# A change to a kernel

A Trainium2 kernel in raw Bass. Each change is traced through the code before it is run; then its result is given, and at the end why.

## The inputs

From the reference program:

~~~python
D_MODEL = 1024
BATCH = 1
SEQ = 512
DEPTH = 2
GRID_W = 64
CTX_LEN = 256
N_MIXERS = 2
HEAD_DIM = 64
N_Q_HEADS = D_MODEL // HEAD_DIM
N_KV_HEADS = N_Q_HEADS // 4
GQA_GROUP = N_Q_HEADS // N_KV_HEADS
Q_DIM = N_Q_HEADS * HEAD_DIM
KV_DIM = N_KV_HEADS * HEAD_DIM
WINDOW = 128
ATTN_BLOCK = 128
ROPE_THETA = 10000.0
ROPE_AXIS_DIM = HEAD_DIM // 2
CONV_WIDTH = 3
D_FF_DENSE = 2816
N_EXPERTS = 8
TOP_K = 2
D_FF_EXPERT = 3584
MOE_BLOCK = 128
LN_EPS = 1e-5
MASK_VALUE = -1e30
DEEPNORM_ALPHA = (2 * DEPTH) ** 0.25
DEEPNORM_BETA = (8 * DEPTH) ** -0.25
N_ATTN_LAYERS = (DEPTH + N_MIXERS - 1) // N_MIXERS
N_CONV_LAYERS = DEPTH // N_MIXERS
N_DENSE_LAYERS = (DEPTH + 1) // 2
N_MOE_LAYERS = DEPTH // 2
kernel_name = 'hybrid_window_gqa_shortconv_moe_dit'
_drawn_inputs = setup_inputs
def setup_inputs(seed: int = 0) -> dict:
    key = jax.random.key(seed)
    ks = jax.random.split(key, 22)
    D = D_MODEL
    def nrm(k, shape, scale):
        return jax.random.normal(k, shape, jnp.float32) * scale
    return {
        'x': nrm(ks[0], (BATCH, SEQ, D), 1.0),
        'c': nrm(ks[1], (BATCH, D), 1.0),
        'ctx': nrm(ks[2], (BATCH, CTX_LEN, D), 1.0),
        'c_ctx': nrm(ks[3], (D,), 1.0),
        'w_mod': nrm(ks[4], (DEPTH, D, 6 * D), 0.5 * D ** -0.5),
        'b_mod': nrm(ks[5], (DEPTH, 6 * D), 0.01),
        'ln_g': 1.0 + nrm(ks[6], (DEPTH, 2, D), 0.02),
        'ln_b': nrm(ks[7], (DEPTH, 2, D), 0.02),
        'attn_w_qkv': nrm(ks[8], (N_ATTN_LAYERS, D, Q_DIM + 2 * KV_DIM), D ** -0.5),
        'attn_w_o': nrm(ks[9], (N_ATTN_LAYERS, Q_DIM, D), Q_DIM ** -0.5 * DEEPNORM_BETA),
        'attn_sink': nrm(ks[10], (N_ATTN_LAYERS, N_Q_HEADS), 0.5),
        'conv_w_in': nrm(ks[11], (N_CONV_LAYERS, D, 3 * D), D ** -0.5),
        'conv_w': nrm(ks[12], (N_CONV_LAYERS, CONV_WIDTH, D), CONV_WIDTH ** -0.5),
        'conv_w_out': nrm(ks[13], (N_CONV_LAYERS, D, D), D ** -0.5 * DEEPNORM_BETA),
        'ffn_w1': nrm(ks[14], (N_DENSE_LAYERS, D, D_FF_DENSE), D ** -0.5),
        'ffn_w3': nrm(ks[15], (N_DENSE_LAYERS, D, D_FF_DENSE), D ** -0.5),
        'ffn_w2': nrm(ks[16], (N_DENSE_LAYERS, D_FF_DENSE, D), D_FF_DENSE ** -0.5 * DEEPNORM_BETA),
        'moe_router': nrm(ks[17], (N_MOE_LAYERS, D, N_EXPERTS), D ** -0.5),
        'moe_w1': nrm(ks[18], (N_MOE_LAYERS, N_EXPERTS, D, D_FF_EXPERT), D ** -0.5),
        'moe_w3': nrm(ks[19], (N_MOE_LAYERS, N_EXPERTS, D, D_FF_EXPERT), D ** -0.5),
        'moe_w2': nrm(ks[20], (N_MOE_LAYERS, N_EXPERTS, D_FF_EXPERT, D), D_FF_EXPERT ** -0.5 * DEEPNORM_BETA),
    }
def setup_inputs(seed=0):
    import zlib
    import numpy as np
    out = dict(_drawn_inputs(seed))
    spreads = {}
    factors = {'ctx': 6.689, 'c_ctx': 3.238, 'b_mod': 6.411, 'attn_sink': 64.0}
    for name, (base, spread) in spreads.items():
        noise = np.random.default_rng([zlib.crc32(name.encode()), seed]).standard_normal(out[name].shape)
        drawn = base * np.exp(spread * noise) if base else spread * noise
        out[name] = __import__('jax').numpy.asarray(drawn.astype(out[name].dtype))
    for name, factor in factors.items():
        out[name] = (out[name] * factor).astype(out[name].dtype)
    return out
~~~

## The kernel

This version passes the check below. Parts that the changes do not touch are left out, as marked.

~~~python
from contextlib import ExitStack, contextmanager
import concourse.bass as bass
from concourse import mybir
F32 = mybir.dt.float32
F32R = mybir.dt.float32r
I32 = mybir.dt.int32
U32 = mybir.dt.uint32
ALU = mybir.AluOpType
ACT = mybir.ActivationFunctionType
AX = mybir.AxisListType
P = 128
D = 1024
KD = D // P
T = 512
CTX = 256
HD = 64
NH = 16
NKV = 4
FF = 2816
NE = 8
FE = 3584
UNIT = 2048
BLK = 128
NBLK = T // BLK
WIN = 3 * BLK
NKEY = CTX + WIN
FF_PARTS = (8, 6, 8)
GROUPS = FE // 512
# ... lines 29 to 34 stand in the diff
SCALE = HD ** -0.5
MASKED = -1e30
DOWN6 = ([0, 1], [2, 3, 4], [5, 6, 7])
NPAIR = NBLK * NH // 2
# ... lines 39 to 50 left out
MOD_A = 8
MOD_E = 12
MOD_B = 4
N_MODB = 7
MOD_AT = {"dn0": 0, "up1": 1, "dn1": 2, "up2": 3, "up2b": 4, "co": 5}
SM = {}
# ... lines 57 to 59 left out
    SM[_n] = (_o, _o + _w)
# ... lines 61 to 63 left out
N_RC = 272
class Turns:
    def __init__(self):
        self.at, self.levels = {}, []
    def n(self, key):
        v = self.at.get(key, 0) + 1
        self.at[key] = v
        for i, per in self.levels:
            if per.get(key):
                v = i * per[key] + v
        return v
    def skip(self, key, k):
        self.at[key] = self.at.get(key, 0) + k
# ... lines 77 to 80 left out
    def loop(self, eng, count, per, start=0):
        before = dict(self.at)
# ... lines 83 to 91 left out
def program(nc, small, xT_in, ctxT_in, rope, maskin, rconst, lnrow, w_mod, w_pre, w_moe, out):
    with ExitStack() as ctx:
        def sem(name):
            return ctx.enter_context(nc.semaphore(name))
        base = 16512
        limit = 229344
        cur = [base]
        def put(name, shape, dt, at=None):
            size = 4
            for s in shape[1:]:
                size *= s
            off = cur[0] if at is None else at
            t = nc.alloc_sbuf_tensor_at(name, shape, dt, offset=off)
            if at is None:
                cur[0] += size
                assert cur[0] <= limit, (name, cur[0])
            else:
# ... lines 109 to 114 stand in the diff
        LO = [put(f"lo{i}", [P, UNIT], F32R) for i in range(3)]
        o_xz = cur[0]
        XZ = put("xz", [P, KD, T], F32)
        o_ah = cur[0]
# ... lines 119 to 125 stand in the diff
        SILC = put("silc", [P, KD, 2], F32)
        IDR = put("idr", [P, P], F32R)
        NRM = put("nrm", [P, NH], F32)
        NM = put("nm", [P, NH], F32)
# ... lines 130 to 134 left out
        cur[0] = (cur[0] + 63) // 64 * 64
        r2 = cur[0]
# ... lines 137 to 174 left out
        XTH = put("xth", [P, KD, CAP], F32R, o_xz)
        XTL = put("xtl", [P, KD, CAP], F32R, o_xz + 8192)
        XR = put("xr", [P, 4, D], F32, r2)
        RAW += [put(f"raw{i}", [P, UNIT], F32, r2 + 16384 + 8192 * (i - 4)) for i in (4, 5)]
        XG = put("xg", [P, 2, D], F32, r2 + 32768)
        HH = put("hh", [P, 2, CAP], F32R, r2 + 40960)
        HL = put("hl", [P, 2, CAP], F32R, r2 + 43008)
        SE = put("se", [P, 2, CAP], F32, r2 + 45056)
        HE = put("he", [P, 2, CAP], F32, r2 + 47104)
# ... lines 184 to 189 left out
        RT = put("rt", [P, N_RC], F32, r2 + 45088)
# ... lines 191 to 207 left out
        OH = put("oh", [P, 2, 4, NE], F32, o + 1504)
        MM = put("mm", [P, 4, NE], F32, o + 1760)
        DD = put("dd", [P, 4, 4], F32, o + 1888)
        PB = put("pb", [P, 4, NE], F32, o + 1952)
        PT1 = put("pt1", [P, 4, NE], F32, o + 2080)
        DF = put("df", [P, 2, 4], F32, o + 2208)
# ... lines 214 to 219 stand in the diff
        GA = put("ga", [P, 2, 4], F32, o + 32)
        RI = put("ri", [P, 16], I32, o + 64)
        assert o + 128 <= limit
        LNR = put("lnr", [P, 2, D], F32, base)
        G2R = put("g2r", [P, D], F32, base + 8192)
        DG = put("dg", [P, KD, P], F32, base + 12288)
        YG = [[put(f"yg{i}{c}", [P, D], F32, base + 16384 + 8192 * i + 4096 * c) for c in range(2)] for i in range(4)]
        ZF = [put(f"zf{i}", [P, D], F32, base + 49152 + 4096 * i) for i in range(4)]
        JUNK = [put(f"junk{i}", [P, D], F32, base + 65536 + 8704 * i) for i in range(2)]
        DGA = put("dga", [P, 8, P], F32, base + 69632)
        ST = put("st", [P, 2, 4], F32, base + 73728)
        STV = put("stv", [P, 4], F32, base + 73760)
        STR = put("str", [P, 4], F32, base + 73792)
# ... lines 233 to 239 stand in the diff
        raw_used = [sem(f"raw_used{i}") for i in range(6)]
        hi_ready = [sem(f"hi_ready{i}") for i in range(6)]
        unit_done = [sem(f"unit_done{i}") for i in range(3)]
        pair_free = [sem(f"pair_free{i}") for i in range(3)]
# ... lines 244 to 261 left out
            "first_half_done", "part_done", "rstd_ready", "shift_ready", "norm_rows", "u_ready", "xn_ready", "t_ready"))
        sg_ready, f_ready, fh_ready, fl_ready = map(sem, ("silu_ready", "f_ready", "fh_ready", "fl_ready"))
        cs_ready, yc_ready = sem("cs_ready"), sem("yc_ready")
        mask_ready, pos_full, gate_in, gate_exp = map(sem, ("choice_ready", "pos_full", "gate_in", "gate_exp"))
# ... lines 266 to 272 stand in the diff
        se_ready, he_ready, hh_ready, hl_ready = map(sem, ("se_ready", "he_ready", "hh_ready", "hl_ready"))
        up_done = [sem("up_first_done"), sem("up_second_done")]
        y_full, ys_a, ys_b, ys_free, y_out = map(sem, ("y_full", "ys_a", "ys_b", "ys_free", "y_out"))
# ... lines 276 to 284 left out
        ident = sm("ident")
        mean_w = sm("mean")
        bmod = sm("bmod").rearrange("p (v t) -> p v t", v=2)
# ... lines 288 to 302 left out
        def ring_per(svs):
            per = {}
            for r in svs:
# ... lines 306 to 312 stand in the diff
                 5: LO5[:].rearrange("p (k n) -> p k n", k=KD)}
        RAW_TURN = {("raw", r): 1 for r in range(6)}
        XT_ORDER = (0, 1, 3, 2)
# ... lines 316 to 354 left out
        def attention_act(act, first_done):
            act.preload_act_table(ACT.Exp)
            for s in range(1, NPAIR + 4):
                p = s - 2
                if 0 <= p < NPAIR:
# ... lines 360 to 362 left out
                    act.activation(PTS[p % 2][:, 0:4, :], turned(0, 4), ACT.Copy).then_inc(pta_ready, 1)
# ... lines 364 to 376 left out
                if q % 2 and q >= 3 and (q - 3) // 2 < NPAIR // 2:
# ... lines 378 to 380 left out
                    act.activation(RROW[t % 2][:], rows_view(), ACT.Copy).then_inc(rrow_ready, 1)
                if s % 2 and s >= 5:
                    t = (s - 5) // 2
                    act.wait_ge(nt_ready, t + 1)
                    act.activation(AH[batch_at(t)], NT[t % 2][:], ACT.Copy).then_inc(oh_ready, 1)
        def attention_dve(dve, tn, late):
# ... lines 387 to 389 left out
            for s in range(NPAIR + 4):
# ... lines 391 to 397 left out
                if s % 2 == 0 and s >= 4 and s // 2 - 2 < NPAIR // 2:
# ... lines 399 to 402 left out
                    dve.tensor_tensor(NT[t % 2][:], out2, RROW[t % 2][:], ALU.mult).then_inc(nt_ready, 1)
# ... lines 404 to 427 left out
        def attention_pe(pe, second_done):
# ... lines 429 to 431 left out
            def scores(s):
# ... lines 433 to 435 left out
                first, last = win[0] * BLK, (win[-1] + 1) * BLK
                def part(f, c, n, keys):
                    rows_ = slice(HD * f, HD * f + HD)
# ... lines 439 to 466 left out
            def row_sums(t):
                pe.wait_ge(rs_ready, t + 1)
                for q in range(2):
                    for f in range(2):
                        h = batch_cols(t).start + 2 * q + f
                        ins = pe.matmul(PSF[HD * f:HD * f + HD, ROWS_AT + q * BLK:ROWS_AT + (q + 1) * BLK],
                                        RS[:, h:h + 1].to_broadcast([P, HD]), ident, start=True, stop=True,
                                        skip_group_check=True, tile_position=(0, HD * f))
# ... lines 475 to 482 left out
            def values(p, chunks):
                b, kp, n = p // 8, p % 8 // 4, n_keys(p)
                for c in chunks:
                    for f in range(2):
# ... lines 487 to 489 left out
                        ins = pe.matmul(PS[HD * f:HD * f + HD, 7, (p % 2) * BLK:(p % 2 + 1) * BLK], v,
                                        PTS[p % 2][:, n * f + c, :], start=(c == 0), stop=(c == n - 1),
                                        skip_group_check=True, tile_position=(0, HD * f))
# ... lines 493 to 531 left out
        def _(sp):
            t = Turns()
            sp.dma_start(SMALL[:], small).then_inc(small_in, 16)
            def load(slot, src):
                sp.wait_ge(raw_used[slot], t.n(("raw", slot)))
                sp.dma_start(RAW[slot][:], src).then_inc(raw_loaded[slot], 16)
# ... lines 538 to 540 left out
            sp.dma_start(CX[:], ctxT_in).then_inc(cxin, 16)
            sp.dma_start(XZ[:], xT_in).then_inc(xin, 16)
            sp.dma_start(MASKF[:], maskin[:, 1, :]).then_inc(mask_in, 16)
            load(1, w_pre[1])
            sp.dma_start(COS[:], rope[:, 0:T]).then_inc(rope_in, 16)
            sp.dma_start(SIN[:], rope[:, T:2 * T]).then_inc(rope_in, 16)
# ... lines 547 to 552 left out
            for name, count, svs in PLAN[2:]:
# ... lines 554 to 559 left out
                else:
                    for j, r in enumerate(svs):
                        load(r, w_pre[u0 + j])
                u0 += count * units
            t.skip(("raw", 3), 1)
            def unit(i):
                return w_moe[bass.ds(i, 1), :, :].rearrange("o p n -> (o p) n") if not isinstance(i, int) else w_moe[i]
# ... lines 567 to 585 stand in the diff
            n_over = sp.value_load(RI[0:1, 11:12], min_val=0, max_val=MAX_OVER)
            with sp.If(n_over > 0):
                with t.loop(sp, n_over, times(RAW_TURN, GROUPS)) as x:
                    e = sp.value_load(RI[0:1, bass.ds(x + 8, 1)], min_val=0, max_val=NE - 1)
                    first_units(e * (6 * GROUPS), (0, 1, 2, 3, 4))
                    with t.loop(sp, GROUPS - 1, RAW_TURN) as g:
                        next_units(e * (6 * GROUPS) + g * 6)
                    load(WHERE[5][0], unit(e * (6 * GROUPS) + (6 * GROUPS - 1)))
            sp.wait_ge(raw_used[WHERE[5][0]], n_over * GROUPS + last_used)
            sp.dma_start(LNR[:], lnrow.rearrange("p (a n) -> p a n", a=2)).then_inc(lnr_in, 16)
            outv = out[0].rearrange("(t p) d -> t p d", p=P)
            for i in range(4):
                sp.wait_ge(out_ready, i + 1)
                sp.dma_start(outv[i], ZF[i][:]).then_inc(out_done, 16)
            sp.wait_ge(out_done, 64)
        @block.gpsimd
        def _(pool):
# ... lines 603 to 605 left out
            with pool.Fori(0, N_ROWS // P) as a:
                pool.dma_start(xg_d[bass.ds(a * P, P), :].rearrange("p (b n) -> p b n", b=2), zeros).then_inc(zeroed, 16)
            with pool.Fori(NE * CAP // P, N_ROWS // P) as a:
                pool.dma_start(yg_d[bass.ds(a * P, P), :].rearrange("p (b n) -> p b n", b=2), zeros).then_inc(zeroed, 16)
            pool.wait_ge(zeroed, ALL_ZEROED)
            pool.wait_ge(ol_ready, 4 * NBLK)
            pool.dma_start(RT[:], rconst).then_inc(rc_in, 16)
# ... lines 613 to 618 left out
            pool.wait_ge(raw_used[3], 1 + 2 + MOD_E // 2)
# ... lines 620 to 622 left out
            for u in range(n_units):
                n, slot = u // MOD_B, u % (2 * MOD_B)
# ... lines 625 to 628 left out
                pool.tensor_tensor(w, w, silc, ALU.mult).then_inc(pool_step, 1)
# ... lines 630 to 634 left out
                pool.tensor_tensor(MSB[:, slot:slot + 1, :], w[:, 0:1, :], w[:, 1:2, :], ALU.add).then_inc(pool_step, 1)
# ... lines 636 to 638 left out
                pool.sem_inc(mod_sums, 1)
            pool.sem_inc(raw_used[3], 1)
            pool.wait_ge(dest_ready, 1)
            for i in range(4):
                pool.wait_ge(ht_ready, i + 1)
                for c in range(2):
                    pool.indirect_dma_start(xg_d[:, :], bass.IndirectOffsetOnAxis(ap=DI[:, c, i:i + 1], axis=0),
                                            HT[:, i, :], None).then_inc(scattered, 16)
            pool.wait_ge(scattered, 16 * 8)
# ... lines 648 to 659 stand in the diff
            with pool.Fori(0, NE - 1) as e:
# ... lines 661 to 678 stand in the diff
            t = Turns()
            def full_split(r, h):
                act.wait_ge(raw_loaded[r], t.n(("raw", r)) * 16)
                act.wait_ge(unit_done[h], t.n(("hs", h)))
                act.activation(HI[h][:], RAW[r][:], ACT.Copy).then_inc(hi_ready[h], 1)
            def done(h):
                act.wait_ge(unit_done[h], t.n(("ud", h)) + 1)
            for s in raw_used:
                act.sem_inc(s, 1)
# ... lines 688 to 693 stand in the diff
            act.sem_inc(ys_a, 1)
            act.wait_ge(small_in, 16)
            act.activation(SILC[:].rearrange("p k v -> p (k v)"), sm("cc"), ACT.Silu)
            act.wait_ge(silp_zero, 1)
            act.activation(SILP[:, :, 0:2], sm("cc").rearrange("p (k v) -> p k v", v=2), ACT.Silu).then_inc(silc_ready, 1)
            act.activation(IDR[:], ident, ACT.Copy).then_inc(idr_ready, 1)
            def mod_row(p):
                act.wait_ge(raw_used[2 * (p % 2) + 1], 2 + p // 2)
                act.activation(MP[p][:], PS[:, p, :], ACT.Copy).then_inc(mrow_ready, 1)
# ... lines 703 to 707 left out
            def mod_part(e):
                act.wait_ge(raw_used[3], 4 + e)
                act.wait_ge(mod_full, 1)
                act.activation(MP[e][:], PS[:, 6, :], ACT.Copy).then_inc(mrow_ready, 1)
# ... lines 712 to 725 left out
            for k in range(KD):
                act.activation(XZ[:, k, :], XZ[:, k, :], ACT.Copy, scale=ALPHA).then_inc(alpha_done, 1)
# ... lines 728 to 730 left out
            act.activation(MASK[:], MASKF[:], ACT.Copy).then_inc(idr_ready, 1)
# ... lines 732 to 737 left out
            def modulated(stage, h, k):
# ... lines 739 to 745 left out
                act.activation(AH[:, k, at], TMP[k % 2][:, at], ACT.Copy).then_inc(ah_ready, 1)
# ... lines 747 to 766 left out
            def high(j):
                r, h = WHERE[j]
                act.wait_ge(raw_loaded[r], t.n(("raw", r)) * 16)
                act.activation(HI_OF[j], raw8(r), ACT.Copy).then_inc(hi_ready[h], 1)
            def gated_tile(b, n, at):
                act.activation(SG[b][:], PS[:, 2 * b, :], ACT.Silu).then_inc(sg_ready, 1)
                act.wait_ge(f_ready, n)
                act.activation(FH[:, at, :].rearrange("p o n -> p (o n)"), TMP[b][:], ACT.Copy).then_inc(fh_ready, 1)
            fl = {"n": 0, "part": 0}
            for name, count, svs in PLAN:
# ... lines 777 to 802 left out
                if name == "conv":
                    def gate_tiles():
                        act.activation(CS[:], PS[:, 0:2, :], ACT.Copy).then_inc(cs_ready, 1)
                    def conv_tiles(i, at):
                        act.wait_ge(yc_ready, i + 1)
                        act.activation(FH[:, at, :], TM2[:], ACT.Copy).then_inc(fh_ready, 1)
# ... lines 809 to 839 left out
                for j, h in enumerate(svs):
# ... lines 841 to 856 left out
                    if name == "kv" and j == 0:
                        act.activation(KC[:].rearrange("p a n -> p (a n)"), PS[:, 2, :], ACT.Copy).then_inc(kv_ready, 1)
                        mod_part(0)
                    if name == "kv" and j == 1:
                        act.activation(VC[:].rearrange("p a n -> p (a n)"), PS[:, 3, :], ACT.Copy).then_inc(kv_ready, 1)
                        act.wait_ge(kv_ready, 2)
                        act.sem_inc(pair_free[1], 1)
                        act.activation(V[:].rearrange("p (b a) n -> p b (a n)", b=2), PS[:, 4:6, :],
                                       ACT.Copy).then_inc(kv_ready, 1)
                        act.wait_ge(kv_ready, 3)
                        act.sem_inc(pair_free[2], 1)
# ... lines 868 to 882 left out
            act.wait_ge(routed, 1)
            act.wait_ge(unit_done[2], t.n(("hs", 2)))
            act.preload_act_table(ACT.Silu)
            def silu(q):
                act.wait_ge(up_done[q], t.n(("up", q)))
# ... lines 888 to 898 stand in the diff
                act.wait_ge(ys_free, r)
                act.activation(YS[:, 0, :].rearrange("p (b n) -> p b n", b=2), PS[:, 4:6, :], ACT.Copy).then_inc(ys_a, 1)
            def group(upto=None):
                silu(0)
                high(0)
                hidden(0)
# ... lines 905 to 917 left out
            def last_group(r):
# ... lines 919 to 922 left out
                hidden(1)
                result(r)
            turn = dict(RAW_TURN)
            turn.update({("up", 0): 1, ("up", 1): 1, "ht": 2})
            turn_e = times(turn, GROUPS)
# ... lines 928 to 933 stand in the diff
                with t.loop(act, GROUPS - 1, turn):
                    group()
                group(e + 1)
            with t.loop(act, GROUPS - 1, turn):
# ... lines 938 to 956 left out
            act.activation(G2R[:].rearrange("p (b n) -> p b n", b=2), PS[:, 0:2, :], ACT.Copy).then_inc(g2_ready, 1)
            for i in range(4):
                act.wait_ge(zf_ready, i + 1)
                act.activation(JUNK[0][:], ZF[i][:], ACT.Copy, scale=1.0 / D, accum_out=ST[:, 0, i:i + 1]).then_inc(st_ready, 1)
                act.activation(JUNK[1][:], ZF[i][:], ACT.Square, scale=D ** -0.5, accum_out=ST[:, 1, i:i + 1]).then_inc(st_ready, 1)
# ... lines 962 to 964 left out
        def _(dve):
            t = Turns()
            def step(ins):
                ins.then_inc(dve_step, 1)
                dve.wait_ge(dve_step, t.n("step"))
            def split(r, h):
                dve.wait_ge(hi_ready[h], t.n(("hs", h)))
                dve.tensor_tensor(LO[h][:], RAW[r][:], HI[h][:].bitcast(F32), ALU.subtract).then_inc(raw_used[r], 1)
# ... lines 973 to 975 left out
            def mod_batch(n):
                first = MOD_A + MOD_E + n * MOD_B
# ... lines 978 to 981 left out
                dve.scalar_tensor_tensor(out=MOD[:, 0, cols_], in0=PS[:, 7, 0:2 * MOD_B], scalar=float(D),
                                         in1=bmod[:, 0, cols_], op0=ALU.mult, op1=ALU.add).then_inc(mod_free, 1)
# ... lines 984 to 990 left out
            dve.tensor_tensor(SEL[:], SEL[:], ident[:, 96:98], ALU.add).then_inc(sel_ready, 1)
            split(0, 0)
            dve.wait_ge(mod_full, t.n("mod"))
            dve.tensor_tensor(MOD[:, :, 0:2 * MOD_A], PS[:, 7, 0:4 * MOD_A].rearrange("p (t v) -> p v t", v=2),
                              bmod[:, :, 0:2 * MOD_A], ALU.add).then_inc(mod_free, 1)
# ... lines 996 to 1001 left out
            for k in range(KD + 1):
                if k < KD:
                    if k >= 2:
                        dve.wait_ge(cxl_ready, k - 1)
                    dve.tensor_scalar(TMP[k % 2][:, 0:CTX], CX[:, k, :], CG[:, k:k + 1], MOD[:, 1, k:k + 1],
                                      ALU.mult, ALU.add).then_inc(ctx_tmp, 1)
                if k >= 1:
                    dve.wait_ge(ctx_tmp, k)
                    dve.wait_ge(cxh_ready, k)
                    dve.tensor_tensor(CXL[:, k - 1, :], TMP[(k - 1) % 2][:, 0:CTX], CXH[:, k - 1, :].bitcast(F32),
                                      ALU.subtract).then_inc(cxl_ready, 1)
            nt = [0]
            def modulate(stage, shift, n_of):
                for k in range(KD):
# ... lines 1016 to 1019 left out
                    dve.tensor_scalar(TMP[k % 2][:], XZ[:, k, :], COEF[:, stage, 0, k:k + 1], shift[:, k:k + 1],
                                      ALU.mult, ALU.add).then_inc(tmp_ready, 1)
# ... lines 1022 to 1178 left out
            for name, count, svs in PLAN:
# ... lines 1180 to 1245 left out
                elif name == "conv":
# ... lines 1247 to 1250 left out
                    def conv_round(i, at, cols_, first):
# ... lines 1252 to 1279 left out
                        dve.tensor_tensor(FL[:, at, :], TM2[:], FH[:, at, :].bitcast(F32),
                                          ALU.subtract).then_inc(fl_ready, 1)
# ... lines 1282 to 1284 left out
                else:
# ... lines 1286 to 1295 left out
                    tiles = DOWN6 if name == "dn1" else [[2 * j, 2 * j + 1] for j in range(4)]
# ... lines 1297 to 1299 left out
                    for j, h in enumerate(svs):
# ... lines 1301 to 1316 left out
                        for k in tiles[j]:
# ... lines 1318 to 1321 left out
                            if lastpart:
# ... lines 1323 to 1325 left out
                                if k % 2:
                                    dve.sem_inc(pair_free[bank // 2], 1)
# ... lines 1328 to 1331 left out
                            else:
                                step(ins)
                                if k % 2:
                                    dve.sem_inc(pair_free[bank // 2], 1)
# ... lines 1336 to 1341 left out
            def by_expert(a):
                return a.rearrange("p (o e) -> p o e", o=1).to_broadcast([P, NBLK, NE])
# ... lines 1344 to 1360 left out
            dve.tensor_tensor(MM[:], OH[:, 0], OH[:, 1], ALU.add).then_inc(mask_ready, 1)
            dve.tensor_tensor(DD[:, 0, :], MX[:, :, 1], MX[:, :, 0], ALU.subtract).then_inc(gate_in, 1)
            def affine_tile(dst, i, first, second):
                src = XR[:, i, :].rearrange("p (b n) -> p b n", b=2)
# ... lines 1365 to 1372 left out
            dve.wait_ge(pos_full, 1)
            step(dve.tensor_copy(RF[:, 0:8], PS[:, 2, 32:40]))
            step(dve.tensor_scalar(OV[:, 0, :], RF[:, 0:8], float(CAP), None, ALU.is_gt))
# ... lines 1376 to 1390 stand in the diff
            step(dve.tensor_copy(RF[:, 11:12], OV[:, 1, 7:8]))
# ... lines 1392 to 1399 stand in the diff
            step(dve.tensor_tensor(GA[:, 1, :], DD[:, 1, :], GA[:, 0, :], ALU.mult))
            dve.wait_ge(spread_full, 4)
            dve.wait_ge(ht_ready, 4)
# ... lines 1403 to 1405 left out
            def gated(q):
                dve.wait_ge(se_ready, t.n("se"))
                dve.tensor_tensor(HE[:], SE[:], up_view(q, 1), ALU.mult).then_inc(he_ready, 1)
            def hidden(q):
                dve.wait_ge(hh_ready, t.n("hh"))
                dve.tensor_tensor(HL[:].rearrange("p a n -> p (a n)"), PS[:, 2 * q, :],
                                  HH[:].rearrange("p a n -> p (a n)").bitcast(F32), ALU.subtract).then_inc(hl_ready, 1)
            def token_tiles(i):
                q = XT_ORDER[i]
                dve.wait_ge(xth_ready, t.n("xth"))
                dve.tensor_tensor(XTL[:, 2 * q:2 * q + 2, :].rearrange("p k n -> p (k n)"), PS[:, q, :],
                                  XTH[:, 2 * q:2 * q + 2, :].rearrange("p k n -> p (k n)").bitcast(F32),
                                  ALU.subtract).then_inc(xtl_ready, 1)
            def result(r):
                dve.wait_ge(y_full, r)
                dve.wait_ge(ys_free, r)
                dve.tensor_copy(YS[:, 1, :].rearrange("p (b n) -> p b n", b=2), PS[:, 6:8, :]).then_inc(ys_b, 1)
# ... lines 1423 to 1451 left out
            dve.sem_inc(ys_b, 1)
# ... lines 1453 to 1515 left out
        def _(pe):
# ... lines 1517 to 1559 left out
            def mod_unit(r, outs):
                pe.wait_ge(raw_loaded[r], t.n(("raw", r)) * 16)
                for k in range(KD):
                    j = 32 * (k % 4)
                    ins = pe.matmul(outs[j:j + 32, :], SILP[:, k, :], raw8(r)[:, k, :], start=(k < 4), stop=(k >= 4),
                                    skip_group_check=True, tile_position=(0, j))
# ... lines 1566 to 1587 left out
            def mod_cols(e):
# ... lines 1589 to 1591 left out
                for c in range(4):
                    at = 4 * e + c
                    ins = pe.matmul(PS[:, 7, at:at + 1], MP[e][:, c * P:(c + 1) * P], SEL[:, 0:1], start=True, stop=True,
                                    skip_group_check=True)
# ... lines 1596 to 1795 left out
            def rows(i):
# ... lines 1797 to 1800 left out
                if i == 2:
                    pe.wait_ge(dest_ready, 1)
# ... lines 1803 to 1806 left out
            def spread(bank, which):
                for k in range(KD):
                    ins = pe.matmul(PS[:, bank + k // 4, (k % 4) * P:(k % 4 + 1) * P],
                                    COEF[:, 3, which, k:k + 1].to_broadcast([P, P]), ident, start=True, stop=True,
                                    skip_group_check=True)
# ... lines 1812 to 1823 left out
            for j in range(4):
                ins = pe.matmul(PS[:, 2, 32:40], ones, MM[:, j, :], start=(j == 0), stop=(j == 3),
                                skip_group_check=True)
# ... lines 1827 to 1833 left out
            pe.wait_ge(routed, 1)
            def arrived(j):
                r, _ = WHERE[j]
                pe.wait_ge(raw_used[r], t.n(("raw", r)) + 1)
            def token_tiles(i):
                q = XT_ORDER[i]
                for k in (2 * q, 2 * q + 1):
                    for s in range(2):
# ... lines 1842 to 1848 stand in the diff
                ks = [k for i in XT_ORDER for k in (2 * i, 2 * i + 1)] if r is not None else list(range(KD))
                for s in range(tiles):
                    cols_ = slice(s * P, (s + 1) * P)
# ... lines 1852 to 1872 stand in the diff
                    for s in range(tiles):
                        cols_ = slice(s * P, (s + 1) * P)
                        for b in range(2):
                            ins = three(PS[:, 4 + 2 * s + b, :], HH[:, k, cols_], HL[:, k, cols_],
                                        hi[:, k, b * 512:(b + 1) * 512], lo[:, k, b * 512:(b + 1) * 512],
                                        first and k == 0, True)
# ... lines 1879 to 1919 stand in the diff
                    pe.wait_ge(xg_in, x * 16 + 16 * (NE + 1))
                    for i in range(4):
                        token_tiles(i)
                    expert(2, x + (NE + 1), False)
            pe.wait_ge(dg_ready, 1)
            for k in range(KD):
                ins = pe.matmul(PS[:, k // 4, (k % 4) * P:(k % 4 + 1) * P], mean_w, DG[:, k, :], start=True, stop=True,
                                skip_group_check=True)
            ins.then_inc(g2_full, 1)
            pe.wait_ge(dga_ready, 1)
            for i in range(4):
# ... lines 1931 to 1933 left out
                for b in range(2):
                    for c in range(2):
                        ins = pe.matmul(PS[:, (2 * i + 2) % 8 + b, :], DGA[:, 2 * i + c, :],
                                        YG[i][c][:, 512 * b:512 * b + 512], start=(c == 0), stop=(c == 1),
                                        skip_group_check=True)
                ins.then_inc(y_mixed, 1)
def kernel(**inputs):
# ... lines 1941 to 1958 left out
    up = np.stack([w1, w3], axis=2).reshape(FF // P, P, UNIT)
# ... lines 1960 to 1970 left out
    for name, count, units in SEGMENTS:
# ... lines 1972 to 1983 left out
    def put(name, v):
        lo, hi = SM[name]
        small[:, lo:hi] = v.reshape(P, hi - lo)
# ... lines 1987 to 2026 left out
~~~

## The check

Each version is built for the chip and then run in the instruction-level simulator with its race detector on. The run must end, and the outputs must be finite and agree with the reference within bounds. A version can fail by a data race, a semaphore race, a deadlock, NaN or inf, wrong values, a read of memory that it has not written, or a refusal by the build. The simulator fills memory that was never written with NaN and refuses most reads of bytes that still belong to an earlier tile.

## Change 1, to the kernel above

~~~diff
--- before.py
+++ after.py
@@ -29,6 +29,10 @@
 CAP = 256
 MAX_OVER = 2 * T // (CAP + 1)
 N_ROWS = (NE + MAX_OVER) * CAP
+PIECE = 32
+PIECE_MAX = 64
+PIECE_ROWS = N_ROWS
+N_PIECED = NE - 1
 ALL_ZEROED = 16 * (N_ROWS + MAX_OVER * CAP) // P
 ALPHA = 4 ** 0.25
 EPS = 1e-5
@@ -109,6 +113,7 @@
                 assert at + size <= limit, (name, at + size)
             return t
         RAW = [put(f"raw{i}", [P, UNIT], F32) for i in range(4)]
+        RAWU = [put(f"raw_up{q}", [P, 2, KD, 256], F32, base + 2 * q * UNIT * 4) for q in range(2)]
         o_hi = cur[0]
         HI = [put(f"hi{i}", [P, UNIT], F32R) for i in range(3)]
         o_lo = cur[0]
@@ -119,7 +124,10 @@
         AH = put("ah", [P, KD, T], F32R)
         o_al = cur[0]
         AL = put("al", [P, KD, T], F32R)
+        o_small = cur[0]
         SMALL = put("small", [P, N_SM], F32)
+        HF = put("hf", [P, 2, PIECE_MAX], F32, o_small + 4 * SM["bmod"][0])
+        assert 2 * PIECE_MAX <= SM["bmod"][1] - SM["bmod"][0]
         MOD = put("mod", [P, 2, 2 * 48], F32)
         COEF = put("coef", [P, 4, 4, KD], F32)
         CG = put("cg", [P, KD], F32)
@@ -214,6 +222,16 @@
         RF = put("rf", [P, 16], F32, o + 2240)
         OV = put("ov", [P, 3, NE], F32, o + 2304)
         ADJ = put("adj", [P, NE], F32, o + 2400)
+        XTF = put("xtf", [P, KD, PIECE_MAX], F32, r2 + 65536)
+        OP = put("op", [P, 2, 4, NE], F32, r2 + 65536)
+        TTF = put("ttf", [P, NE, GROUPS], F32, r2 + 65792)
+        BACK = put("back", [P, 2, 4], U32, o + 2592)
+        PIECE_ADD = put("piece_add", [P, NE], F32, o + 2624)
+        PIECED = put("pieced", [P, NE], F32, o + 2656)
+        INP = put("inp", [P, 4, NE], F32, o + 2688)
+        TT = put("tt", [P, NE * GROUPS], I32, o + 2816)
+        BEFORE = put("before", [P, NE], F32, o + 3040)
+        assert o + 3072 <= r2 + 68608
         YS = put("ys", [P, 2, D], F32, r2 + 68608)
         o = r2 + 68000 // 32 * 32
         DI = put("di", [P, 2, 4], U32, o)
@@ -233,7 +251,7 @@
         SQM = put("sqm", [P, 4], F32, base + 73856)
         PS = ctx.enter_context(nc.psum_tensor("ps", [P, 8, 512], F32))
         xg_d = nc.dram_tensor("dispatched_x", [N_ROWS, D], F32).ap()
-        yg_d = nc.dram_tensor("expert_y", [N_ROWS, D], F32).ap()
+        yg_d = nc.dram_tensor("expert_y", [N_ROWS + NE * PIECE_MAX, D], F32).ap()
         small_in, xin, cxin, rope_in, mask_in, rc_in, lnr_in = map(sem, (
             "small_in", "x_in", "ctx_in", "rope_in", "mask_in", "routing_const_in", "lnrow_in"))
         raw_loaded = [sem(f"raw_loaded{i}") for i in range(6)]
@@ -266,7 +284,8 @@
         wra_ready, wsum_ready, spread_full, ht_ready, xr_ready = map(sem, (
             "router_scaled", "router_sums", "affine_rows_full", "ht_ready", "xr_ready"))
         tr_full, tr_free = sem("rows_full"), sem("rows_free")
-        dest_ready, routed = sem("dest_ready"), sem("routed")
+        dest_ready, routed, back_ready = sem("dest_ready"), sem("routed"), sem("gather_rows_ready")
+        piece_read = [sem(f"piece_read_{n}") for n in ("up_first", "up_second", "down_first", "down_second")]
         zero_ready, zeroed, scattered = sem("zero_ready"), sem("zeroed"), sem("scattered")
         ht_full = sem("ht_full")
         xg_in, xt_full, xth_ready, xtl_ready = map(sem, ("xg_in", "xt_full", "xth_ready", "xtl_ready"))
@@ -306,7 +325,8 @@
                 for key in ("raw", "hs", "ud"):
                     per[(key, r)] = per.get((key, r), 0) + 1
             return per
-        WHERE = {0: (0, 0), 1: (1, 1), 5: (2, 5), 2: (3, 3), 3: (4, 4), 4: (5, 2)}
+        WHERE = {0: (0, 0), 1: (1, 1), 2: (2, 3), 3: (3, 4), 4: (5, 2), 5: (4, 5)}
+        READER = {0: 0, 1: 0, 2: 1, 3: 1, 4: 2, 5: 3}
         HI_OF = {0: HIA[:, 0], 1: HIA[:, 1], 2: HIB[:, 0], 3: HIB[:, 1], 4: HI[2][:].rearrange("p (k n) -> p k n", k=KD),
                  5: HI5[:].rearrange("p (k n) -> p k n", k=KD)}
         LO_OF = {0: LOA[:, 0], 1: LOA[:, 1], 2: LOB[:, 0], 3: LOB[:, 1], 4: LO[2][:].rearrange("p (k n) -> p k n", k=KD),
@@ -567,19 +587,25 @@
             def first_units(at, units):
                 for j in units:
                     load(WHERE[j][0], unit(at + j))
-            def next_units(at):
+            def next_units(at, read=None):
+                def after_piece(j, src):
+                    if read is not None:
+                        sp.wait_ge(piece_read[READER[j]], read[0] if j == 5 else read[1])
+                    load(WHERE[j][0], src)
                 for j in (0, 1):
-                    load(WHERE[j][0], unit(at + (6 + j)))
-                load(WHERE[5][0], unit(at + 5))
+                    after_piece(j, unit(at + (6 + j)))
+                after_piece(5, unit(at + 5))
                 for j in (2, 3, 4):
-                    load(WHERE[j][0], unit(at + (6 + j)))
-            first_units(0, (0, 1, 2))
+                    after_piece(j, unit(at + (6 + j)))
+            first_units(0, (0, 1, 2, 3))
             sp.wait_ge(stats_full, 5)
-            first_units(0, (3, 4))
+            first_units(0, (4,))
             sp.wait_ge(routed, 1)
             sp.wait_ge(xg_in, 16)
             with t.loop(sp, NE * GROUPS - 1, RAW_TURN) as g:
-                next_units(g * 6)
+                now = sp.value_load(TT[0:1, bass.ds(g, 1)], min_val=1, max_val=NE * GROUPS + 1)
+                then = sp.value_load(TT[0:1, bass.ds(g + 1, 1)], min_val=1, max_val=NE * GROUPS + 1)
+                next_units(g * 6, (now, then))
             load(WHERE[5][0], unit((NE * GROUPS - 1) * 6 + 5))
             last_used = t.n(("raw", WHERE[5][0]))
             t.skip(("raw", WHERE[5][0]), -1)
@@ -648,12 +674,18 @@
             def rows(buf, i):
                 at = slice(i * CAP, (i + 1) * CAP) if isinstance(i, int) else bass.ds(i * CAP, CAP)
                 return buf[at, :].rearrange("(s p) n -> p s n", p=P)
-            def store(i, n):
+            def store(i, n, pieces):
                 pool.wait_ge(ys_a, n + 1)
                 pool.wait_ge(ys_b, n + 1)
                 pool.sem_inc(pool_turn, 1)
                 pool.dma_start(rows(yg_d, i), YS[:]).then_inc(y_out, 16)
-                pool.wait_ge(y_out, n * 16)
+                if pieces:
+                    to = yg_d[bass.ds(i * PIECE_MAX + PIECE_ROWS, PIECE_MAX), :].rearrange("(u t) n -> t u n", t=PIECE)
+                    for c in range(4):
+                        pool.dma_start(to[:, :, c * 256:(c + 1) * 256],
+                                       YS[c * PIECE:(c + 1) * PIECE, 1, 0:512].rearrange("p (u n) -> p u n", u=2)
+                                       ).then_inc(y_out, 16)
+                pool.wait_ge(y_out, n * 80 if pieces else (n + 4 * N_PIECED) * 16)
                 pool.sem_inc(ys_free, 1)
             pool.wait_ge(routed, 1)
             pool.dma_start(XG[:], rows(xg_d, 0)).then_inc(xg_in, 16)
@@ -661,18 +693,19 @@
                 pool.wait_ge(xt_full, e * 4 + 4)
                 pool.sem_inc(pool_turn, 1)
                 pool.dma_start(XG[:], rows(xg_d, e + 1)).then_inc(xg_in, 16)
-                store(e, e + 1)
+                store(e, e + 1, True)
             n_over = pool.value_load(RI[0:1, 11:12], min_val=0, max_val=MAX_OVER)
-            store(NE - 1, NE)
+            store(NE - 1, NE, False)
             with pool.If(n_over > 0):
                 with pool.Fori(0, n_over) as x:
                     pool.dma_start(XG[:], rows(xg_d, x + NE)).then_inc(xg_in, 16)
-                    store(x + NE, x + (NE + 1))
+                    store(x + NE, x + (NE + 1), False)
             pool.sem_inc(y_done, 1)
+            pool.wait_ge(back_ready, 1)
             for i in range(4):
                 for c in range(2):
                     pool.indirect_dma_start(YG[i][c][:, :], None, yg_d[:, :],
-                                            bass.IndirectOffsetOnAxis(ap=DI[:, c, i:i + 1], axis=0)
+                                            bass.IndirectOffsetOnAxis(ap=BACK[:, c, i:i + 1], axis=0)
                                             ).then_inc(yg_in[i], 16)
         @block.scalar
         def _(act):
@@ -688,6 +721,8 @@
             for s in unit_done:
                 act.sem_inc(s, 1)
             for s in pair_free:
+                act.sem_inc(s, 1)
+            for s in piece_read:
                 act.sem_inc(s, 1)
             act.sem_inc(mod_free, 1)
             act.sem_inc(ys_free, 1)
@@ -888,11 +923,15 @@
                 act.activation(SE[:], up_view(q, 0), ACT.Silu).then_inc(se_ready, 1)
             def hidden(q):
                 act.wait_ge(ht_full, t.n("ht"))
-                act.activation(HH[:].rearrange("p a n -> p (a n)"), PS[:, 2 * q, :], ACT.Copy).then_inc(hh_ready, 1)
+                act.activation(HH[:].rearrange("p a n -> p (a n)"), PS[:, 2 * q, :], ACT.Copy)
+                act.activation(HF[:], PS[:, 2 * q, :].rearrange("p (k n) -> p k n", k=2)[:, :, P:P + PIECE_MAX],
+                               ACT.Copy).then_inc(hh_ready, 1)
             def token_tiles(i):
                 q = XT_ORDER[i]
                 act.wait_ge(xt_full, t.n("xt"))
-                act.activation(XTH[:, 2 * q:2 * q + 2, :].rearrange("p k n -> p (k n)"), PS[:, q, :],
+                act.activation(XTH[:, 2 * q:2 * q + 2, :].rearrange("p k n -> p (k n)"), PS[:, q, :], ACT.Copy)
+                act.activation(XTF[:, 2 * q:2 * q + 2, :],
+                               PS[:, q, :].rearrange("p (k n) -> p k n", k=2)[:, :, P:P + PIECE_MAX],
                                ACT.Copy).then_inc(xth_ready, 1)
             def result(r):
                 act.wait_ge(y_full, r)
@@ -928,6 +967,7 @@
             turn_e["xt"] = 4
             for j in (2, 3, 4):
                 high(j)
+            act.wait_ge(back_ready, 1)
             for i in range(4):
                 token_tiles(i)
             with t.loop(act, NE - 1, turn_e) as e:
@@ -1376,15 +1416,16 @@
             step(dve.tensor_tensor_scan(OV[:, 1, :], RT[:, 0:8], OV[:, 0, :], 0.0, ALU.mult, ALU.add))
             step(dve.tensor_scalar(ADJ[:], OV[:, 1, :], float(CAP), float((NE - 2) * CAP), ALU.mult, ALU.add))
             dve.tensor_scalar(PT1[:].rearrange("p t e -> p (t e)"), PS[:, 2, 0:32], float(CAP), None, ALU.is_ge)
+            dve.tensor_scalar(INP[:].rearrange("p t e -> p (t e)"), PS[:, 2, 0:32], float(P), None, ALU.is_ge)
             step(dve.tensor_tensor(ADJ[:], ADJ[:], RT[:, 264:272], ALU.subtract))
             dve.tensor_tensor(PB[:], PS[:, 2, 0:4 * NE].rearrange("p (b e) -> p b e", b=NBLK), by_expert(RT[:, 264:272]),
                               ALU.add)
             step(dve.tensor_tensor(PT1[:], PT1[:], by_expert(ADJ[:]), ALU.mult))
             step(dve.tensor_tensor(PB[:], PB[:], PT1[:], ALU.add))
             for c in range(2):
-                ins = dve.tensor_tensor(OH[:, c], OH[:, c], PB[:], ALU.mult)
+                ins = dve.tensor_tensor(OP[:, c], OH[:, c], PB[:], ALU.mult)
             step(ins)
-            step(dve.tensor_reduce(DF[:], OH[:], AX.X, ALU.add))
+            step(dve.tensor_reduce(DF[:], OP[:], AX.X, ALU.add))
             dve.tensor_copy(DI[:], DF[:]).then_inc(dest_ready, 1)
             for i in range(1, 4):
                 row_tile(i)
@@ -1392,8 +1433,35 @@
             for x in range(MAX_OVER):
                 step(dve.tensor_scalar(OV[:, 2, :], OV[:, 1, :], float(x), None, ALU.is_le))
                 step(dve.tensor_reduce(RF[:, 8 + x:9 + x], OV[:, 2, :], AX.X, ALU.add))
-            step(dve.tensor_copy(RI[:, 0:12], RF[:, 0:12]))
+            counts = RF[:, 0:8]
+            iota = RT[:, 256:264]
+            dve.tensor_scalar(PIECED[:], counts, float(P), None, ALU.is_gt)
+            dve.tensor_scalar(BEFORE[:], counts, float(P + PIECE), None, ALU.is_gt)
+            step(dve.tensor_scalar(PIECE_ADD[:], iota, float(PIECE_MAX - CAP), float(PIECE_ROWS - P), ALU.mult, ALU.add))
+            step(dve.tensor_tensor(BEFORE[:], BEFORE[:], PIECED[:], ALU.add))
+            step(dve.scalar_tensor_tensor(out=PIECED[:], in0=counts, scalar=float(P + PIECE_MAX), in1=PIECED[:],
+                                          op0=ALU.is_le, op1=ALU.mult))
+            step(dve.scalar_tensor_tensor(out=PIECED[:], in0=iota, scalar=float(N_PIECED), in1=PIECED[:],
+                                          op0=ALU.is_lt, op1=ALU.mult))
+            step(dve.scalar_tensor_tensor(out=counts, in0=counts, scalar=float(P + PIECE_MAX), in1=BEFORE[:],
+                                          op0=ALU.is_gt, op1=ALU.add))
+            dve.tensor_copy(RI[:, 0:12], RF[:, 0:12])
+            step(dve.tensor_tensor_scan(BEFORE[:], RT[:, 0:8], PIECED[:], 0.0, ALU.mult, ALU.add))
+            dve.tensor_tensor(TTF[:], PIECED[:].rearrange("p (e o) -> p e o", o=1).to_broadcast([P, NE, GROUPS]),
+                              iota[:, 0:GROUPS].rearrange("p (o g) -> p o g", o=1).to_broadcast([P, NE, GROUPS]), ALU.mult)
+            step(dve.tensor_tensor(BEFORE[:], BEFORE[:], PIECED[:], ALU.subtract))
+            step(dve.tensor_scalar(BEFORE[:], BEFORE[:], float(GROUPS), 1.0, ALU.mult, ALU.add))
+            step(dve.tensor_tensor(TT[:].rearrange("p (e g) -> p e g", e=NE), TTF[:],
+                                   BEFORE[:].rearrange("p (e o) -> p e o", o=1).to_broadcast([P, NE, GROUPS]), ALU.add))
             dve.sem_inc(routed, 1)
+            step(dve.tensor_tensor(PIECE_ADD[:], PIECE_ADD[:], PIECED[:], ALU.mult))
+            step(dve.tensor_tensor(INP[:], INP[:], by_expert(PIECE_ADD[:]), ALU.mult))
+            step(dve.tensor_tensor(PB[:], PB[:], INP[:], ALU.add))
+            for c in range(2):
+                ins = dve.tensor_tensor(OP[:, c], OH[:, c], PB[:], ALU.mult)
+            step(ins)
+            step(dve.tensor_reduce(DF[:], OP[:], AX.X, ALU.add))
+            dve.tensor_copy(BACK[:], DF[:]).then_inc(back_ready, 1)
             dve.wait_ge(gate_exp, 1)
             step(dve.tensor_scalar(DD[:, 2, :], DD[:, 1, :], 1.0, None, ALU.add))
             step(dve.reciprocal(GA[:, 0, :], DD[:, 2, :]))
@@ -1842,7 +1910,17 @@
                         ins = pe.transpose(PS[:, q, (k % 2) * CAP + s * P:(k % 2) * CAP + (s + 1) * P],
                                            XG[:, s, k * P:(k + 1) * P], ident)
                 ins.then_inc(xt_full, 1)
-            def up(q, tiles, r=None, hidden=None):
+            def piece_up(q, pieces):
+                outs = PS[:, 2 * q + 1, :].rearrange("p (a n) -> p a n", a=2)
+                for u in range(pieces):
+                    for k in range(KD):
+                        for j in range(4):
+                            ins = pe.matmul(outs[PIECE * j:PIECE * (j + 1), :, 64 * u:64 * u + 64],
+                                            XTF[:, k, PIECE * u:PIECE * (u + 1)], RAWU[q][:, :, k, 64 * j:64 * j + 64],
+                                            start=(k == 0), stop=(k == KD - 1), skip_group_check=True,
+                                            tile_position=(0, PIECE * j))
+                ins.then_inc(piece_read[q], 1)
+            def up(q, tiles, r=None, hidden=None, pieces=0):
                 for j in (2 * q, 2 * q + 1):
                     arrived(j)
                 hi, lo = ((HIA, LOA), (HIB, LOB))[q]
@@ -1852,21 +1930,42 @@
                     for i, k in enumerate(ks):
                         if r is not None and s == 0 and i % 2 == 0:
                             pe.wait_ge(xtl_ready, r * 4 - (3 - i // 2))
+                        if pieces and i == (0 if r is None else KD - 1):
+                            piece_up(q, pieces)
                         ins = three(PS[:, 2 * q + s, :], XTH[:, k, cols_], XTL[:, k, cols_],
                                     hi[:, :, k, :], lo[:, :, k, :], i == 0, i == KD - 1)
                         if hidden is not None and (s, i) == (0, 2):
-                            turn_hidden(hidden, tiles)
+                            turn_hidden(hidden, tiles, pieces)
                 ins.then_inc(up_done[q], 1)
-            def turn_hidden(q, tiles):
+            def turn_hidden(q, tiles, pieces=0):
                 pe.wait_ge(he_ready, t.n("he"))
                 for k in range(2):
                     for s in range(tiles):
                         ins = pe.transpose(PS[:, 2 * q, k * CAP + s * P:k * CAP + (s + 1) * P],
                                            HE[:, s, k * P:(k + 1) * P], ident)
+                for u in range(pieces):
+                    for h in range(2):
+                        rows_ = slice(64 * h, 64 * h + 64)
+                        ins = pe.matmul(PS[rows_, 2 * q, :].rearrange("p (k n) -> p k n", k=2)[:, :, P + PIECE * u:P + PIECE * (u + 1)],
+                                        HE[:, 1, 64 * u:64 * u + 64],
+                                        ident.rearrange("p (k h n) -> p k h n", k=2, h=2)[:, :, h, :], start=True, stop=True,
+                                        skip_group_check=True, tile_position=(0, 64 * h))
                 ins.then_inc(ht_full, 1)
-            def down(q, tiles, first=False):
+            def piece_down(q, pieces, first):
+                w = RAW[WHERE[4 + q][0]][:].rearrange("p (k n) -> p k n", k=2)
+                for u in range(pieces):
+                    for k in range(2):
+                        for c in range(4):
+                            ins = pe.matmul(PS[PIECE * c:PIECE * (c + 1), 6, 256 * u:256 * u + 256],
+                                            HF[:, k, PIECE * u:PIECE * (u + 1)], w[:, k, 256 * c:256 * c + 256],
+                                            start=(first and k == 0), stop=True, skip_group_check=True,
+                                            tile_position=(0, PIECE * c))
+                ins.then_inc(piece_read[2 + q], 1)
+            def down(q, tiles, first=False, pieces=0):
                 arrived(4 + q)
                 pe.wait_ge(hl_ready, t.n("hl"))
+                if pieces:
+                    piece_down(q, pieces, first)
                 hi = (HI[2], HI5)[q][:].rearrange("p (k n) -> p k n", k=2)
                 lo = (LO[2], LO5)[q][:].rearrange("p (k n) -> p k n", k=2)
                 for k in range(2):
@@ -1879,41 +1978,55 @@
                 return ins
             turn = {("raw", r): 1 for r in range(6)}
             turn.update({"he": 2, "hl": 2})
-            def expert(tiles, r, more):
-                up(0, tiles, r)
-                up(1, tiles, hidden=0)
+            def expert(tiles, r, more, pieces=0):
+                up(0, tiles, r, pieces=pieces)
+                up(1, tiles, hidden=0, pieces=pieces)
                 pe.wait_ge(ys_a, r)
                 pe.wait_ge(ys_b, r)
-                down(0, tiles, True)
-                turn_hidden(1, tiles)
+                down(0, tiles, True, pieces)
+                turn_hidden(1, tiles, pieces)
                 with t.loop(pe, GROUPS - 1, turn):
-                    up(0, tiles)
-                    down(1, tiles)
-                    turn_hidden(0, tiles)
-                    up(1, tiles)
-                    down(0, tiles)
-                    turn_hidden(1, tiles)
+                    up(0, tiles, pieces=pieces)
+                    down(1, tiles, pieces=pieces)
+                    turn_hidden(0, tiles, pieces)
+                    up(1, tiles, pieces=pieces)
+                    down(0, tiles, pieces=pieces)
+                    turn_hidden(1, tiles, pieces)
                 if more:
                     pe.wait_ge(xg_in, r * 16 + 16)
                     for i in range(3):
                         token_tiles(i)
-                down(1, tiles).then_inc(y_full, 1)
+                down(1, tiles, pieces=pieces).then_inc(y_full, 1)
                 if more:
                     token_tiles(3)
-            def either(e, r, more):
-                count = pe.value_load(RI[0:1, bass.ds(e, 1)], min_val=0, max_val=T)
+            def kind_of(e):
+                return pe.value_load(RI[0:1, bass.ds(e, 1)], min_val=0, max_val=3)
+            def pieced(e, r):
+                kind = kind_of(e)
                 saved = dict(t.at)
-                with pe.If(count < P + 1):
-                    expert(1, r, more)
+                with pe.If(kind < 1):
+                    expert(1, r, True)
+                for n in (1, 2):
+                    t.at = dict(saved)
+                    with pe.If(kind == n):
+                        expert(1, r, True, n)
+                t.at = dict(saved)
+                with pe.If(kind > 2):
+                    expert(2, r, True)
+            def whole(e, r):
+                kind = kind_of(e)
+                saved = dict(t.at)
+                with pe.If(kind < 1):
+                    expert(1, r, False)
                 t.at = saved
-                with pe.If(count > P):
-                    expert(2, r, more)
+                with pe.If(kind > 0):
+                    expert(2, r, False)
             pe.wait_ge(xg_in, 16)
             for i in range(4):
                 token_tiles(i)
             with t.loop(pe, NE - 1, times(turn, GROUPS)) as e:
-                either(e, e + 1, True)
-            either(NE - 1, NE, False)
+                pieced(e, e + 1)
+            whole(NE - 1, NE)
             n_over = pe.value_load(RI[0:1, 11:12], min_val=0, max_val=MAX_OVER)
             with pe.If(n_over > 0):
                 with t.loop(pe, n_over, times(turn, GROUPS)) as x:
~~~

### Trace

1. The diff, hunk by hunk.
   - Constants: PIECE 32, PIECE_MAX 64, PIECE_ROWS 2816, N_PIECED 7.
   - `RAWU[q]` views raw0/1 and raw2/3. `HF` lies over the `bmod` columns of SMALL.
   - XTF, OP, TTF go at r2+65536 and up; BACK, PIECE_ADD, PIECED, INP, TT, BEFORE at o+2592..o+3072.
   - `yg_d` grows by 512 rows. New semaphores are `back_ready` and `piece_read[4]`.
   - WHERE is remapped and READER added. SP `next_units` waits on `piece_read`.
   - Pool `store` gains four DMAs and new `y_out` targets; the gather uses BACK.
   - ACT seeds `piece_read`, writes HF and XTF, and waits for `back_ready`.
   - DVE uses OP for products and computes kinds, TT and BACK.
   - PE gains `piece_up`, `piece_down`, a pieced `turn_hidden`, and four branches.

2. Raw aliases. RAWU is 2*8*256*4 = 16384 bytes at base and base+16384, exactly raw0/1 and raw2/3. WHERE puts units 0..3 in slots 0..3, unit 4 in slot 5, unit 5 in slot 4. `piece_down` reads `RAW[WHERE[4 + q][0]]`, slots 5 and 4. READER agrees.

3. Can SP overwrite raw bytes still being read? TT[7e+g] = 1 + 7*(pieced experts before e) + pieced_e*g. Trip 0 with expert 0 pieced: now = 1, then = 2. Units 0..4 of group 1 wait for 2, which is the seed plus group 0's read. Unit 5 of group 0 waits for 1. Trip 6 has then = TT[7] = 8. Trip 54 reads TT[55], the last element of 56. The final unpaced load of slot 4 replaces a unit of expert 7, which `iota < 7` keeps unpieced. The line `sp.wait_ge(piece_read[READER[j]], ...)` closes this.

4. Store counts. With pieces each turn posts 5*16 = 80, so n = 7 gives 560. The turn for n = 8 waits for (8+28)*16 = 576 = 560+16. An overflow turn n = 9 waits for 592. These agree.

5. Return rows. PIECE_ADD = -192e + 2688, so 256e + pos becomes 2816 + 64e + (pos-128). For e = 6, pos = 191 this is 3263, below 2816+512 = 3328. The piece store writes at 64i+2816. This matches.

6. Pieced layout. `piece_up` puts columns 64j..64j+63 for token t on partition 32j+t. `turn_hidden` with the identity slice k,h picks partition 64k+32h+t, so j = 2k+h, and writes partition 64h+c of half k: column 128k+64h+c. `piece_down` then contracts half k with `w[:, k, ...]`. The layout is right. Operands are F32 SBUF inputs into PSUM at column tiles 32j or 64h, starting on matching partitions.

7. Accumulation in `piece_down` for pieces = 2, first = True. Bank 6, quadrant c:
   - u=0,k=0 has start and writes columns 0..255; u=0,k=1 adds.
   - u=1,k=0 again has `start=(first and k == 0)` true. The Trainium skill's PSUM page says a first-flag matmul clears the written bits of the whole 2 KiB bank in each quadrant it touches. Columns 0..255 keep data but lose bits.
   - The next call has first = False. Its u=0,k=0 finds clear bits and overwrites.
   
   The first 256 hidden columns' contribution is therefore lost for tokens 128..159 of any expert of kind 2. Kind 2 needs a count of 161 to 192 in experts 0..6. With an average of 128 that is plausible but not certain. It is a wrong-value fault if the input reaches it.

8. `piece_up` repeats start per u as well, but each u finishes all eight k before the next starts and nothing adds later. That case is harmless.

9. What shares bytes with XTF? Its size is 8*64*4 = 2048 bytes, r2+65536 to r2+67584. The assignment of `o` is left out. The printed constraints are `assert o + 3072 <= r2 + 68608`, so o <= r2+65536. DI, GA and RI occupy r2+68000..68128, and RI must stay live while TT is written and used. At o = r2+65536, ADJ ends at r2+67968, BACK starts at r2+68128 exactly behind RI, and BEFORE ends at r2+68608 exactly at YS. A slightly smaller o would put BACK or its neighbours over RI. The layout points to o = r2+65536.

10. Then the bytes XTF covers, o+0..o+2048, include OH (1504..1760), MM (1760..1888), DD (1888..1952), and part of PB (1952..2080). Are all of these dead when ACT writes XTF? ACT's gate is `act.wait_ge(back_ready, 1)`, raised by the BACK copy. OH, PB and OP are last read in the printed lines before that copy, and in-order DVE steps with waits cover them. MM was consumed by the position sums before `pos_full`.

11. DD is different. After the BACK copy DVE runs `step(dve.tensor_scalar(DD[:, 2, :], DD[:, 1, :], ...))`, `reciprocal(GA[:, 0, :], DD[:, 2, :])` and `tensor_tensor(GA[:, 1, :], DD[:, 1, :], ...)`. DD[:,1] is at o+1904..1920 and DD[:,2] at o+1920..1936. XTF row k=7 is at o+1792..2048. ACT writes it in `token_tiles(2)`, where XT_ORDER gives q = 3, k = 6 and 7.

12. Is there another order from those DVE reads to the ACT write? ACT waits for `back_ready`, raised too early, and `xt_full`. PE raises `xt_full` after `routed` and `xg_in`, and its `token_tiles` has no DVE wait. Pool loads XG after `routed`. `high(2..4)` wait only for raw loads. `gate_exp` orders ACT before DVE, the opposite way. In the printed lines nothing orders the DD read and write before the XTF write. DVE would usually be ahead, since three short operations face two earlier token tiles on ACT, but likely timing is not an order.

13. Other overlaps. HF needs 128 words; the assert bounds it by `bmod`, whose visible readers precede routing. TTF and OP die before `back_ready`. TT at o+2816 lies beyond XTF and below YS, so SP may read it throughout. RT shares SE's bytes, but its printed readers precede `routed`, and SE follows `up_done`.

14. HF and XTF reuse. HF is rewritten after the next `ht_full`, which PE issues after `piece_down`. XTF is rewritten after `xt_full`, issued after the last `piece_up`. TensorE matmuls complete in program order, so both close. `piece_up` for q = 0 on the first group sits at i = 7, behind the last `xtl_ready` wait, so bank 1 has been read out.

15. Weighing. Step 11's overlap on DD, for which the printed lines show no order, lies on every path, whatever the routing, and comes before any expert result; it rests on the deduced `o`. Step 7 gives lost partial sums only when an expert has kind 2. The forecast is that the race detector stops the run first, at ACT's XTF write against DVE's gate computation in DD, with wrong values as the second possibility.

Verdict before the run: it fails with a data race (chance of passing: 23 in 100).

### Result

The version read memory that it had not written, or went out of bounds.

~~~text
RuntimeError: Attempt to read data for sbuf tensor raw_up0_53 (id: 10) accessed memory that's potentially conflicting with
  - raw0_49 (line 108, 
~~~

## Trying a fix

The message, cut after its first conflict, says that a read named through `raw_up0`, tensor id 10, touched bytes that conflict with `raw0`; "line 108" in it belongs to the entry for `raw0`. `RAWU[0]` starts at `base` and spans the 16384 bytes of raw0 and raw1. SP's `load` writes them as `RAW[slot]`, and nothing writes through `RAWU`. The first `piece_up` then reads them as `RAWU[q]`, so the bytes still belong to another tensor. Step 2 checked the addresses but not this ownership. The added `RAWU` line and its use in `piece_up` set it off; `RAWU[1]` over raw2 and raw3 has the same slip. The read must go through the tensor that was written. Loading through `RAWU` would move the conflict to the reads in ACT and DVE.

~~~diff
--- before.py
+++ after.py
@@ -114,5 +114,4 @@
             return t
         RAW = [put(f"raw{i}", [P, UNIT], F32) for i in range(4)]
-        RAWU = [put(f"raw_up{q}", [P, 2, KD, 256], F32, base + 2 * q * UNIT * 4) for q in range(2)]
         o_hi = cur[0]
         HI = [put(f"hi{i}", [P, UNIT], F32R) for i in range(3)]
@@ -1914,10 +1913,12 @@
                 outs = PS[:, 2 * q + 1, :].rearrange("p (a n) -> p a n", a=2)
                 for u in range(pieces):
-                    for k in range(KD):
-                        for j in range(4):
-                            ins = pe.matmul(outs[PIECE * j:PIECE * (j + 1), :, 64 * u:64 * u + 64],
-                                            XTF[:, k, PIECE * u:PIECE * (u + 1)], RAWU[q][:, :, k, 64 * j:64 * j + 64],
-                                            start=(k == 0), stop=(k == KD - 1), skip_group_check=True,
-                                            tile_position=(0, PIECE * j))
+                    for a in range(2):
+                        w = RAW[WHERE[2 * q + a][0]][:].rearrange("p (k n) -> p k n", k=KD)
+                        for k in range(KD):
+                            for j in range(4):
+                                ins = pe.matmul(outs[PIECE * j:PIECE * (j + 1), a, 64 * u:64 * u + 64],
+                                                XTF[:, k, PIECE * u:PIECE * (u + 1)], w[:, k, 64 * j:64 * j + 64],
+                                                start=(k == 0), stop=(k == KD - 1), skip_group_check=True,
+                                                tile_position=(0, PIECE * j))
                 ins.then_inc(piece_read[q], 1)
             def up(q, tiles, r=None, hidden=None, pieces=0):
~~~

Each matmul now reads one raw tensor under the name its load wrote. All eight k of one weight half finish before the next half starts, so the later start flag destroys no open sum in the bank. The last matmul still raises `piece_read`, and space is unchanged. The larger risk is what the refusal hid: the repeated start in `piece_down` of step 7 if an expert has kind 2. Chance of passing: 34 in 100.

The patched version passed the check.

The run confirms that the refusal ends once `piece_up` reads each weight under its `RAW` name; the patched version was not run on a chip. The same weight bytes enter the same sums, so the patch only quiets the check. It gives up the matmul that covered both weight halves: 64 matmuls per 32 tokens instead of 32. The pass does not clear `piece_down`'s repeated start flag.

## Why change 1 failed

The rule comes from the message: the simulator ties bytes to the tensor they were written under and refused this read through another allocation at the same address. Before the change, the readers of these loads whose operand is printed in full, such as `full_split` and `split`, named the `RAW` tensor that the load had filled; others go through `raw8`, whose definition is left out.

On a chip the two names mean the same bytes. `arrived` waits on `raw_used`, which follows the load, and `piece_read` holds back the next load. This fault would therefore not harm a chip (not run): checker only.

The trace in hindsight. Step 2 went wrong. It found `RAWU` "exactly raw0/1 and raw2/3" and took equal addresses as enough. It did not ask which instruction writes under the name `raw_up0`.

Step 11's race on `DD` depends on `o`, whose assignment is left out. The patch leaves the printed accesses to `DD` and the writes of `XTF` alone, and the patched version passed with the race detector on. So the forecast of a race was not borne out; whether the missing order exists in a left-out line stays open.

Step 7's arithmetic stands: at u=1, k=0, `start=(first and k == 0)` clears the bits of columns 0..255 in bank 6, and the next call's u=0, k=0 matmul overwrites the partial sum. The patched version keeps those lines. Its pass does not clear them for a chip or for a count of 161 to 192; no run shows which counts occurred.

To carry over. When a change adds a second allocation over live bytes to get another shape, find a write made under the new name before its first read. If there is none, this simulator refuses most such reads, a plain matmul's operand among them; reading through the tensor that was written, or a view of it, avoids that.
